# Transformer trunk with gated mixers, output projection, Strassen MLP and gated embeddings

A Trainium2 kernel in Tile, and a series of changes to it. Each change is traced through the code, then its result is given.

The kernel handles 2048 tokens as four blocks q of 512 and 1024 features as eight blocks d of 128. The fp32 operands of `project` and `product` are split into a high and a low F32R part, and each such product adds high·high, high·low and low·high in PSUM. After the mixers, a loop over `order` makes, or takes from `held`, 32 output products from `w_out` weights (tag whl, three slots, staged through two raw slots) and `xin[q]` operands, and the MLP then works on two token blocks at a time with seven Strassen operand lists in `tops`. Moving operands take ring tiles from `ra` (10 slots) and `rb` (18 slots), which `next_pool` hands out in a cycle of 28 turns, and the raw values of the MLP's operands sit in 16 y slots. TensorE keeps the written order, every eighth matmul issued through `mm` calls `tick`, which advances the generators in `agenda`, and tile dependencies order the engines.

## The kernel

This version passes the check below. Parts that the changes do not touch are left out, as marked.

~~~python
from contextlib import ExitStack
from functools import partial
import numpy as np
import concourse.bass as bass
import concourse.tile as tile
from concourse import mybir
from concourse._compat import with_exitstack
F32 = mybir.dt.float32
F32R = mybir.dt.float32r
BF16 = mybir.dt.bfloat16
U32 = mybir.dt.uint32
AF = mybir.ActivationFunctionType
ALU = mybir.AluOpType
AX = mybir.AxisListType
PSUM = bass.MemoryType.PSUM
DRAM = bass.MemoryType.DRAM
P = 128
T = 2048
D = 1024
KD = D // P
QT = 512
NQ = T // QT
NC = QT // P
FF = 4096
PLE = 256
EPS = 1e-6
LEVELS = (1, 2, 4, 8, 16, 32, 64)
SB = 32
NB = P // SB
GR = P // (NC * NB)
GC = SB // GR
R_PREMIX, R_POSTMIX, R_PREMLP, R_POSTMLP, R_PLE = 0, 8, 16, 24, 32
R_GNORM, R_HNORM, R_LB, R_CONV = 40, 41, 42, 46
N_ROWS = R_CONV + 48
C_IDENT, C_NEG, C_UNIT, C_MASK = 0, 1, 3, 4
N_CONST = C_MASK + len(LEVELS)
OUT_ORDER = ("00 01 02 03 04 05 06 07 17 16 15 12 13 14 10 11 20 21 30 22 31 23 32 24 33 34 25 26 27 35 36 37")
SHARE = 6
OUT_STEPS = (1, 5) + tuple(range(7, 20)) + (20, 26)
OUT_LAST = (1, 4) + tuple(range(5, 18)) + (19, 23)
MLP_STEPS = (1, 5) + tuple(range(7, 25, 2))
AMID_STEPS = (1, 5) + tuple(range(12, 39, 3))
A_STEPS = ((3, 6, 7, 8, 9, 10, 12, 14) + tuple(range(16, 24)) + (24, 26, 28, 30, 32, 34, 36)
           + tuple(o for c in range(38, 54, 4) for o in (c, c + 1.5, c + 2.5))
           + (53, 55, 57, 59, 60, 61, 63, 64))
I_STEPS = (22,)
B_STEPS = (24, 26, 28, 30, 32, 34, 36, 38, 40, 42, 44, 45, 46, 48, 50, 52, 53, 54, 56, 57)
A_AHEAD = (-8, -6)
A_FIRST = (3, 7, 8, 8, 9, 10, 12, 14) + tuple(range(16, 24)) + (24, 26, 29, 32, 34, 36, 37)
A_LAST = (A_STEPS[:16] + (24, 25, 27, 28, 29, 30, 31) + tuple(range(32, 44))
          + (44, 46, 48, 49, 50, 51, 53, 54))
B_LAST = tuple(range(24, 34)) + (35, 36, 37, 39, 41, 42, 43, 44, 46, 47)
LAST = 44
def constants():
# ... lines 55 to 60 left out
    c[:, C_UNIT] = (i % SB == GC * (j % GR) + i // SB)
    for n, s in enumerate(LEVELS):
        if s == 1:
            m = j // 2 == i % (P // 2)
# ... lines 65 to 69 left out
def trunk(ctx, tc, x, xT, pT, vecs, w_in, w_ab, gdn_a_log, gdn_dt_bias, w_out, w_up, w_down,
          w_ple, w_gate, consts, out):
    nc = tc.nc
    V, S, G, PE = nc.vector, nc.scalar, nc.gpsimd, nc.tensor
    cp = ctx.enter_context(tc.tile_pool(name="cp", bufs=1))
    ra = ctx.enter_context(tc.tile_pool(name="ra", bufs=10))
    wctx = ctx.enter_context(ExitStack())
    wp = wctx.enter_context(tc.tile_pool(name="wp", bufs=3, side="right"))
    st = ctx.enter_context(tc.tile_pool(name="st", bufs=2))
    sm = ctx.enter_context(tc.tile_pool(name="sm", bufs=3))
    dr = ctx.enter_context(tc.tile_pool(name="dr", bufs=1, space=DRAM))
    pm = ctx.enter_context(tc.tile_pool(name="pm", bufs=2, space=PSUM))
    pp = ctx.enter_context(tc.tile_pool(name="pp", bufs=4, space=PSUM))
    ph = pp
    po = ctx.enter_context(tc.tile_pool(name="po", bufs=2, space=PSUM))
    def bank(name, pool=None):
        return (pool or pm).tile([P, QT], F32, tag="ps", name=name)
    def blk(c):
        return slice(c * P, (c + 1) * P)
    mixers = ctx.enter_context(ExitStack())
    cm = mixers.enter_context(tc.tile_pool(name="cm", bufs=1))
    cst = cm.tile([P, N_CONST, P], F32, name="cst")
    rows = cp.tile([N_ROWS, P], F32, name="rows")
    dec = cp.tile([4, 2], F32, name="dec")
# ... lines 94 to 97 left out
    cols = cp.tile([P, N_ROWS], F32, name="cols")
    ple_w = cp.tile([P, KD], F32, name="ple_w")
    def col(r):
        return cols[:, r : r + 1]
    lg = cols[:, R_LB : R_LB + 4]
    bounds = cp.tile([P, 5, 4], F32, name="bounds")
    lb, lb1, ha, hna, hb = (bounds[:, i] for i in range(5))
    nexpa = cp.tile([4, 1], F32, name="nexpa")
# ... lines 106 to 120 left out
    mhalf = cp.tile([P, NC], F32, name="mhalf")
    V.memset(mhalf, -0.5)
    one = cm.tile([P, P], F32, name="one")
    ones = cp.tile([P, P], F32R, name="ones")
    V.memset(one, 1.0)
    V.tensor_copy(ones, one)
    def rsqrt(v):
        G.tensor_tensor(v, v, mhalf, ALU.pow)
    def split(t, eng, raw):
        S.activation(t[:, 0], raw, AF.Copy)
        eng.tensor_tensor(t[:, 1], raw, t[:, 0], ALU.subtract)
    def weights(name, src, k=KD):
        w = wp.tile([P, 2, k, P], F32R, tag="whl", name=f"w_{name}")
        raw = wp.tile([P, k, P], F32, tag="raw", name=f"raw_{name}", bufs=2)
        nc.sync.dma_start(raw, src)
        split(w, G, raw)
        return w
    cached, sumd = {}, {}
    def keep(key, w):
        c = dr.tile([P, 2 * KD * P], F32, name=f"cache_{key}")
        nc.sync.dma_start(c, w.bitcast(F32).rearrange("p h k n -> p (h k n)"))
        cached[key] = c
    def reload(key, name):
        w = wp.tile([P, 2, KD, P], F32R, tag="whl", name=f"w_{name}")
        nc.sync.dma_start(w.bitcast(F32).rearrange("p h k n -> p (h k n)"), cached[key])
        return w
    def gemm(ps, terms):
        n = len(terms)
        for i, (a, b) in enumerate(terms):
            PE.matmul(ps, a, b, start=i == 0, stop=i == n - 1)
    def project(ps, w, xt):
        terms = []
        for k, xk in enumerate(xt):
            terms += [(w[:, 0, k, :], xk[:, 0, :]), (w[:, 0, k, :], xk[:, 1, :]), (w[:, 1, k, :], xk[:, 0, :])]
        gemm(ps, terms)
    def operand(pool, src, name, scale=None, rsb=None, raw=None, stage=None):
        if raw is None:
            raw = stage.tile([P, QT], F32, tag="ld", name=f"raw_{name}", bufs=2)
# ... lines 159 to 161 left out
        t = pool.tile([P, 2, QT], F32R, tag="ring", name=name)
        split(t, V, raw)
        return t
    def plain(t):
        return t[:, 1].bitcast(F32)
    def split_in_place(t):
        S.activation(t[:, 0], plain(t), AF.Copy)
        V.tensor_tensor(t[:, 1], plain(t), t[:, 0], ALU.subtract)
    pair, turns = [False], [0]
    def squares(acc, src, k, name, eng=V):
        if acc is None:
            acc = st.tile([P, QT], F32, tag="acc", name=f"acc_{name}", bufs=3)
            S.activation(acc, src, AF.Square)
        else:
            turns[0] += 1
            if pair[0] and turns[0] % 2:
                sq = st.tile([P, QT], F32, tag="late", name=f"sq_{name}_{k}")
            else:
                sq = st.tile([P, QT], F32, tag="sq", name=f"sq_{name}_{k}", bufs=1)
            S.activation(sq, src, AF.Square)
            eng.tensor_tensor(acc, acc, sq, ALU.add)
        return acc
    def spread(m, name):
        rd = dr.tile([1, QT], F32, name=f"rd_{name}")
        nc.sync.dma_start(rd.rearrange("o (p n) -> (o p) n", n=NC), m)
        return rd
    def spread_load(rd, name, pool=None, tag="rsb", bufs=2):
        rsb = (pool or st).tile([P, QT], F32, tag=tag, name=f"rsb_{name}", bufs=bufs)
        nc.sync.dma_start(rsb, rd.broadcast_to([P, QT]))
        return rsb
    def row_norm(acc, scale, eps, name):
        out = []
        for _ in norm_steps(acc, scale, eps, name, out.append):
            pass
        return out[0]
    def tok(q):
        return slice(q * QT, (q + 1) * QT)
    mixd = [[dr.tile([P, QT], F32, name=f"mixd{q}_{k}") for k in range(KD)] for q in range(NQ)]
    h1d = [[dr.tile([P, QT], F32, name=f"h1d{q}_{k}") for k in range(KD)] for q in range(NQ)]
    h2d = [[dr.tile([P, QT], F32, name=f"h2d{q}_{k}") for k in range(KD)] for q in range(NQ)]
    ed = [[dr.tile([P, QT], F32, name=f"ed{q}_{k}") for k in range(KD)] for q in range(NQ)]
    ple_r = [None] * NQ
    def norm_steps(acc, scale, eps, name, done, pool=None):
        hl = st.tile([P, 2, QT], F32R, tag="hl", name=f"hl_{name}", bufs=1)
        split(hl, V, acc)
        yield
        ps = bank(f"nrm_{name}", pool or pp)
        PE.matmul(ps, ones, hl[:, 0, :], start=True, stop=False)
        PE.matmul(ps, ones, hl[:, 1, :], start=False, stop=True)
        row = acc[0:1, :]
        S.activation(row, ps[0:1, :], AF.Copy)
        sd = dr.tile([1, QT], F32, name=f"sd_{name}")
        nc.sync.dma_start(sd, row)
        yield
        m = sm.tile([P, NC], F32, tag="m", name=f"m_{name}")
# ... lines 217 to 221 left out
        rd = dr.tile([1, QT], F32, name=f"rd_{name}")
        nc.sync.dma_start(rd.rearrange("o (p n) -> (o p) n", n=NC), m)
        done(rd)
    def stage_ple(i, name):
        raw = wp.tile([P, KD, P], F32, tag="raw", name=f"raw_{name}", bufs=2)
        nc.sync.dma_start(raw.rearrange("p (d k) n -> p d k n", k=2),
                          w_ple[4 * i : 4 * i + 4].rearrange("d p k n -> p d k n"))
        def ready(eng):
            w = wp.tile([P, 2, KD, P], F32R, tag="whl", name=f"w_{name}")
            for half in range(2):
                sl = slice(half * KD // 2, (half + 1) * KD // 2)
                split(w[:, :, sl], eng, raw[:, sl])
            return w
        return ready
    def embed_tile(q, d, w, pt, accs, pool, bufs):
        ps = bank(f"mme_{q}_{d}")
        project(ps, w[:, :, 2 * (d % 4) : 2 * (d % 4) + 2], pt)
        e = pool.tile([P, QT], F32, tag="ld", name=f"e{q}_{d}", bufs=bufs)
        S.activation(e, ps, AF.Copy)
        accs[q] = squares(accs[q], ps, d, f"e{q}")
        return lambda: nc.sync.dma_start(ed[q][d], e)
    ctx.enter_context(tc.manual_schedule(engines={mybir.EngineType.PE}))
    x_r, xts, accs = {}, {0: []}, {0: None, 1: None}
    turn, second = [0], []
    def next_pool():
        turn[0] += 1
        return ra if (turn[0] - 1) % 28 < 10 else second[0]
    xin = {}
    def mix_operands(q):
        xin[q] = []
        for k in range(KD):
            t = next_pool().tile([P, 2, QT], F32R, tag="ring", name=f"mixT{q}_{k}")
            nc.sync.dma_start(plain(t), mixd[q][k])
            split_in_place(t)
            xin[q].append(t)
            yield
    order = [(int(s[0]), int(s[1])) for s in OUT_ORDER.split()]
    load_of, last_use, tile_of = [], [], []
    for j, (q, d) in enumerate(order):
        recent = [n for n in range(len(tile_of)) if tile_of[n] == d and n in load_of[-SHARE:]]
        if not recent:
            recent = [len(tile_of)]
            tile_of.append(d)
            last_use.append(j)
        load_of.append(recent[0])
        last_use[recent[0]] = j
    staged_out, ready = {}, {}
    def ready_at(n):
        return 0 if n < 3 else sorted(last_use[:n])[n - 3] + 1
    def stage_at(n):
        return 0 if n < 4 else ready_at(n - 2) + 1
    def stage_out(n):
        staged_out[n] = wp.tile([P, KD, P], F32, tag="raw", name=f"raw_out{n}", bufs=2)
        nc.sync.dma_start(staged_out[n], w_out[tile_of[n]])
    def ready_out(n):
        ready[n] = wp.tile([P, 2, KD, P], F32R, tag="whl", name=f"w_out{n}")
        split(ready[n], V, staged_out.pop(n))
    clock, agenda = [0], {}
    def tick():
        for gen in agenda.pop(clock[0], ()):
            next(gen, None)
        clock[0] += 1
    def half():
        for gen in agenda.pop(clock[0] - 0.5, ()):
            next(gen, None)
    with ExitStack() as ectx:
        es = ectx.enter_context(tc.tile_pool(name="es", bufs=1))
        with tc.manual_schedule(engines={mybir.EngineType.SP, mybir.EngineType.Activation, mybir.EngineType.DVE}):
            ple0 = stage_ple(0, "plea0")
            praw = [es.tile([P, 2, QT], F32, name=f"praw{q}") for q in range(2)]
            nc.sync.dma_start(praw[0], pT[:, tok(0)].rearrange("(k p) t -> p k t", p=P))
            rows4 = x[tok(0), :].rearrange("(p c) d -> p c d", c=NC)
            xs = es.tile([P, NC, D], F32, name="xs")
            for c in range(0, NC, 2):
# ... lines 296 to 299 left out
            nc.sync.dma_start(dec[:, 1:2], gdn_dt_bias.rearrange("o h -> h o"))
            nc.sync.dma_start(praw[1], pT[:, tok(1)].rearrange("(k p) t -> p k t", p=P))
            ple1 = stage_ple(1, "plea1")
            xraw = es.tile([P, KD, QT], F32, name="xraw")
            def load_xraw(ks):
                for k in ks:
                    nc.sync.dma_start(xraw[:, k : k + 2],
                                      xT[k * P : (k + 2) * P, tok(0)].rearrange("(k p) t -> p k t", p=P))
            load_xraw((0, 2))
            ple = [ple0(V), None]
            pts = [[operand(ra, None, f"pT{q}_{k}", raw=praw[q][:, k]) for k in range(2)] for q in range(1)]
            ss = sm.tile([P, NC], F32, tag="ss", name="ss_x0")
            for c in range(NC):
# ... lines 313 to 315 left out
                else:
                    S.activation(xs[:, c], xs[:, c], AF.Square, accum_out=ss[:, c : c + 1])
            V.tensor_scalar(ss, ss, 1.0 / D, EPS, ALU.mult, ALU.add)
            rsqrt(ss)
            stores = []
# ... lines 321 to 326 left out
            x_r[0] = spread(ss, "x0")
            rsb = spread_load(x_r[0], "x0")
            load_xraw((4, 6))
            nc.sync.dma_start(cst[:, C_NEG:], consts[:, C_NEG:])
            done = []
            def scale_x(k):
                if k < KD:
                    V.scalar_tensor_tensor(xraw[:, k], xraw[:, k], col(R_PREMIX + k), rsb, ALU.mult, ALU.mult)
            def put_x():
                k = len(xts[0])
                xts[0].append(operand(ra, None, f"xt0_{k}", raw=xraw[:, k]))
# ... lines 338 to 349 left out
    with mixers as mctx:
        mp = mctx.enter_context(tc.tile_pool(name="mp", bufs=1))
        m2 = mctx.enter_context(tc.tile_pool(name="m2", bufs=2))
        def flat(t):
            return t.rearrange("p a b -> p (a b)")
        def mt(name, tag, bufs=1, shape=(P, NC, P)):
            return mp.tile(list(shape), F32, tag=tag, name=name, bufs=bufs)
        hist = mp.tile([P, 12, 3], F32, name="hist")
        bound = mp.tile([P, 12, 3], F32, name="bound")
        V.memset(bound, 0.0)
        um = {lev: mp.tile([P, NC // 2, P], F32, name=f"um{lev}") for lev in (5, 6)}
        part = {lev: mp.tile([P, NC // 2, P], F32, name=f"part{lev}") for lev in (5, 6)}
        xt_full = mp.tile([P, NC, P], F32, name="xt_full")
# ... lines 363 to 365 left out
        for h in range(8):
            s0 = mp.tile([P, P], F32, tag=f"S{h}", name=f"S{h}_0", bufs=2)
            G.memset(s0, 0.0)
            state[h] = s0
        def x_scale(q):
            ss2 = sm.tile([P, 2, NC], F32, tag="ss2", name=f"ss2_x{q}")
            rows4 = x[tok(q), :].rearrange("(p c) d -> p c d", c=NC)
            halves, loaded = [(c, a) for c in range(NC) for a in range(2)], []
            for i in range(len(halves) + 1):
                if i < len(halves):
                    c, a = halves[i]
                    t = m2.tile([P, QT], F32, tag="ld", name=f"xs{q}_{c}_{a}", bufs=2)
# ... lines 378 to 384 left out
            ss = sm.tile([P, NC], F32, tag="ss", name=f"ss_x{q}")
# ... lines 386 to 390 left out
        def stage(name, src, k=KD):
            raw = wp.tile([P, k, P], F32, tag="raw", name=f"raw_{name}", bufs=2)
            nc.sync.dma_start(raw, src)
            def ready():
                w = wp.tile([P, 2, k, P], F32R, tag="whl", name=f"w_{name}")
                split(w, V, raw)
                return w
            return ready
        def decays(ps, q):
            gb = mt(f"gb_{q}", "gb", 1, (36, QT))
            sp = m2.tile([4, QT], F32, tag="tmp", name=f"sp_{q}")
            se = m2.tile([4, QT], F32, tag="th", name=f"se_{q}")
# ... lines 403 to 413 left out
            gd = dr.tile([4, QT], F32, name=f"gd{q}")
# ... lines 415 to 425 left out
            gcol = sm.tile([P, NC, 36], F32, tag="gcol", name=f"gcol_{q}", bufs=2)
# ... lines 427 to 429 left out
        def boundary():
            w = cols[:, R_CONV : R_CONV + 36].rearrange("p (t j) -> p t j", t=3)
            V.tensor_tensor(bound, hist, w[:, 0, :, None].broadcast_to([P, 12, 3]), ALU.mult)
            for tap, n in ((1, 2), (2, 1)):
                t = sm.tile([P, 12, n], F32, tag="bt", name=f"bt{tap}", bufs=1)
                V.tensor_tensor(t, hist[:, :, tap:], w[:, tap, :, None].broadcast_to([P, 12, n]), ALU.mult)
                V.tensor_tensor(bound[:, :, :n], bound[:, :, :n], t, ALU.add)
        def conv_silu(ps, j, name, tag, bufs, back):
            acc = m2.tile([P, QT], F32, tag="tmp", name=f"acc_{name}")
# ... lines 439 to 444 left out
            y = m2.tile([P, QT], F32, tag=tag, name=f"y_{name}", bufs=bufs)
            def last():
                if back:
                    S.activation(even(y), even(acc), AF.Silu)
                    S.activation(odd(y), odd_back(acc), AF.Silu)
                else:
                    S.activation(y, acc, AF.Silu)
            call(clock[0] + 1, last)
            return y
        def by_pair(t):
            return t.rearrange("p (n two) i -> p n two i", two=2)
        def odd_back(t):
            return t.rearrange("p (n two b i) -> p n two b i", two=2, b=NB, i=SB)[:, :, 1, ::-1]
        def odd(t):
            return t.rearrange("p (n two b i) -> p n two b i", two=2, b=NB, i=SB)[:, :, 1]
        def even(t):
            return t.rearrange("p (n two i) -> p n two i", two=2, i=P)[:, :, 0]
        def turned(src, name, pool=None):
            ps = bank(f"t_{name}", pool)
            for c in range(NC):
                PE.transpose(ps[:, blk(c)], src[:, blk(c)], ident)
            return ps
        def gate(ps, name):
            zt = m2.tile([P, QT], F32, tag="zt", name=f"zt_{name}", bufs=4)
            S.activation(zt, ps, AF.Silu)
            return zt
        def finish(q, h, pso, zt, extra, eps, n):
            og = st.tile([P, QT], F32, tag="late", name=f"og_{n}")
            sq = st.tile([P, QT], F32, tag="acc", name=f"osq_{n}", bufs=3)
# ... lines 474 to 486 left out
        def rows_of(g):
            return slice(g * SB, (g + 1) * SB)
        def gdn_mixer(q, h, live):
# ... lines 490 to 496 left out
            cd = sm.tile([P, NC], F32, tag="cd", name=f"cd_{n}")
            tail = sm.tile([P, NC], F32, tag="tail", name=f"tail_{n}")
# ... lines 499 to 509 left out
            ssk = sm.tile([P, NC], F32, tag="ssk", name=f"ssk_{n}")
            rk = sm.tile([P, NC], F32, tag="rk", name=f"rk_{n}")
            both_cc = sm.tile([P, 2, NC], F32, tag="cc", name=f"cc_{n}")
            cc, ncc = both_cc[:, 0], both_cc[:, 1]
            inv = sm.tile([P, NC], F32, tag="inv", name=f"inv_{n}")
            psk = turned(kT, f"k{n}", pp)
            ktail = mt(f"kt_{n}", "ktail", 2)
            for c in range(NC):
                junk = m2.tile([P, P], BF16, tag="jk", name=f"jk_{n}_{c}")
# ... lines 519 to 532 left out
            q2 = m2.tile([P, QT], F32, tag="q2", name=f"q2_{n}")
# ... lines 534 to 556 left out
            ud = dr.tile([NC, NB, SB, SB], F32, name=f"ud_{n}")
# ... lines 558 to 586 left out
            xd = dr.tile([NC, NB, SB, SB], F32, name=f"xd_{n}")
# ... lines 588 to 597 left out
            def pairs(out, lhsT, rhs):
                for p in range(2):
                    PE.matmul(out[:, p], lhsT[:, p], rhs[:, p], start=True, stop=True)
            def two(t):
                return t.rearrange("p (n two) i -> p n (two i)", two=2)
            def pair_bank(name):
                return bank(f"{name}_{n}", pp)[:, : QT // 2].rearrange("p (a i) -> p a i", a=2)
# ... lines 605 to 633 left out
            for c in range(NC):
# ... lines 635 to 637 left out
                r = m2.tile([P, P], F32, tag="r", name=f"r_{n}_{c}", bufs=1)
# ... lines 639 to 642 left out
                w = m2.tile([P, P], F32, tag="w", name=f"w_{n}_{c}")
# ... lines 644 to 647 left out
                s2 = mp.tile([P, P], F32, tag=f"S{h}", name=f"S_{n}_{c}", bufs=2)
# ... lines 649 to 654 left out
        def side(t, n, s, late):
            h = n // 2
            return bass.AP(t.tensor, t.offset + (s if late else 0),
                           [list(t.ap[0]), [h - s if late else h + s, 2], [2 * s, h // (2 * s)], [1, s]])
        def side_of_chunks(t, s, late):
            return bass.AP(t.tensor, t.offset + (s if late else 0),
                           [list(t.ap[0]), [QT // 2 - s if late else QT // 2 + s, 2], [P, 2], [2 * s, P // (2 * s)], [1, s]])
        def fold(dst, src, func, scale=1.0):
            for odd in range(2):
                t = src.rearrange("p (n two t) -> p n two t", two=2, t=P)[:, :, odd]
                S.activation(dst[:, odd * QT // 2 : (odd + 1) * QT // 2].rearrange("p (n t) -> p n t", t=P),
                             t[:, :, ::-1] if odd else t, func, scale=scale)
        def hgrn_mixer(q, h, live):
# ... lines 668 to 676 left out
            def by_half(t, s):
                return t.rearrange("p (a n s) -> p a n s", a=2, s=s)
# ... lines 679 to 687 left out
            for lev, s in enumerate(LEVELS):
# ... lines 689 to 714 left out
                if 2 * s < P:
                    keys = m2.tile([P, QT // 2], F32, tag="keys", name=f"keys_{n}_{lev}")
# ... lines 717 to 731 left out
            s3 = mp.tile([P, NC - 1, P], F32, tag="Sx", name=f"Sx_{n}")
            s = [state[4 + h]] + [s3[:, c] for c in range(NC - 1)]
            s.append(mp.tile([P, P], F32, tag=f"S{4 + h}", name=f"S_{n}", bufs=2))
# ... lines 735 to 751 left out
        def to_k(ps, q, h, g, b):
            g["k"] = conv_silu(ps, 4 + h, f"kg{q}_{h}", "kT", 2, True)
        def to_q(ps, q, h, g, b):
            g["q"] = conv_silu(ps, h, f"qg{q}_{h}", "qT", 2, False)
        def to_v(ps, q, h, g, b):
            g["v"] = conv_silu(ps, 8 + h, f"vg{q}_{h}", "vT", 1, True)
        def to_z(ps, q, h, g, b):
            g["z"] = gate(ps, f"zg{q}_{h}")
        def to_f(ps, q, h, g, b):
            n = f"h{q}_{h}"
            th = m2.tile([P, QT], F32, tag="th", name=f"th_{n}")
            fold(th, ps, AF.Tanh, 0.5)
            f = m2.tile([P, QT], F32, tag="f", name=f"f_{n}", bufs=1)
            qk = m2.tile([P, 2, QT], F32, tag="qk", name=f"qk_{n}")
# ... lines 766 to 768 left out
        def to_i(ps, q, h, g, b):
            iT = m2.tile([P, QT], F32, tag="tmp", name=f"iT_h{q}_{h}")
            fold(iT, ps, AF.Copy)
            b["i"] = iT
        def turn_i(q, h, b):
            n = f"h{q}_{h}"
            v = m2.tile([P, NC, P], F32, tag="v", name=f"v_{n}", bufs=2)
            S.activation(flat(v), turned(b.pop("i"), f"i{n}", ph), AF.Copy)
            b["v"] = v
            yield
        def to_hq(ps, q, h, g, b):
            fold(b["qk"][:, 0], ps, AF.Silu)
        def to_hg(ps, q, h, g, b):
            b["z"] = gate(ps, f"gh{q}_{h}")
        KINDS = ((4, to_k), (0, to_q), (8, to_v), (12, to_z), (16, to_f), (20, to_i), (24, to_hq), (28, to_hg))
        decay = {}
        works = []
        def at(t, gen, offsets):
            for o in offsets:
                agenda.setdefault(t + o, []).append(gen)
        def call(t, fn):
            def once():
                fn()
                yield
            at(t, once(), (0,))
        STEPS = SPT = 3
# ... lines 795 to 811 left out
        def stage_work(j):
            if j < len(works) and works[j][3] == 0:
                staged[j] = stage(works[j][0], works[j][2])
        def split_work(j):
            if j < len(works):
                split_w[j] = staged.pop(j)() if j in staged else reload(works[j][1], works[j][0])
        def keep_work(j):
            if works[j][3] == 0:
                keep(works[j][1], split_w[j])
        def load_x(q):
            rsb = spread_load(x_r[q], f"x{q}", m2, "rsx", 1)
            raws = {}
            def load(k):
                raws[k] = m2.tile([P, QT], F32, tag="ld", name=f"raw_xt{q}_{k}", bufs=2)
                nc.sync.dma_start(raws[k], xT[blk(k), tok(q)])
            def scale(k):
                V.scalar_tensor_tensor(raws[k], raws[k], col(R_PREMIX + k), rsb, ALU.mult, ALU.mult)
            def ready(k):
                t = ra.tile([P, 2, QT], F32R, tag="ring", name=f"xt{q}_{k}")
                split(t, V, raws.pop(k))
                xts[q].append(t)
# ... lines 833 to 836 left out
            for k in (2, 4):
                t = wp.tile([P, 2, QT], F32, tag="raw", name=f"raw_xt{q}_{k}", bufs=2)
# ... lines 839 to 853 left out
        def down_sums(g):
            a = [wp.tile([P, 2, QT], F32, tag="raw", name=f"wd{g}_{i}", bufs=2) for i in range(2)]
# ... lines 856 to 865 left out
            for i, names in enumerate((("2", "3"), ("4", "1"))):
                c = dr.tile([P, 2 * QT], F32, name=f"sumd{g}_{i}")
# ... lines 868 to 949 left out
    ctx.enter_context(tc.tile_pool(name="pad", bufs=1)).tile([P, 48], F32, name="pad")
    second.append(ctx.enter_context(tc.tile_pool(name="rb", bufs=18, reuse_waits="tile")))
    f2 = ctx.enter_context(tc.tile_pool(name="f2", bufs=1, reuse_waits="tile"))
    octx = ctx.enter_context(ExitStack())
    tp = octx.enter_context(tc.tile_pool(name="tp", bufs=2, reuse_waits="tile"))
    beat = [0]
    def later(gen, offsets):
        for o in offsets:
            agenda.setdefault(clock[0] + o, []).append(gen)
    def mm(ps, a, b, start, stop):
        if beat[0] % 8 == 0:
            tick()
        beat[0] += 1
        PE.matmul(ps, a, b, start=start, stop=stop)
    def product(ps, w, xt, start=True, stop=True):
        terms = []
        for wk, xk in zip(w, xt):
            terms += [(wk[0], xk[:, 0, :]), (wk[0], xk[:, 1, :]), (wk[1], xk[:, 0, :])]
        n = len(terms)
        for i, (a, b) in enumerate(terms):
            mm(ps, a, b, start and i == 0, stop and i == n - 1)
    def columns(*tiles):
        return [(t[:, 0, k, :], t[:, 1, k, :]) for t in tiles for k in range(t.shape[2])]
    def ytile(name):
        return f2.tile([P, QT], F32, tag="y", name=name, bufs=16)
    def late(src, name):
        t = st.tile([P, QT], F32, tag="late", name=name)
        nc.sync.dma_start(t, src)
        return t
    h1_r = [None] * NQ
    def rstd_steps(acc, scale, eps, name, done, pool=None, home=None, wait=False):
        hl = st.tile([P, 2, QT], F32R, tag="hl", name=f"hl_{name}", bufs=1)
        split(hl, V, acc)
        yield
        ps = bank(f"nrm_{name}", pool or pp)
        PE.matmul(ps, ones, hl[:, 0, :], start=True, stop=False)
        PE.matmul(ps, ones, hl[:, 1, :], start=False, stop=True)
        r = home() if home else st.tile([P, QT], F32, tag="rsb", name=f"r_{name}", bufs=2)
        t = st.tile([P, QT], F32, tag="sq", name=f"rr_{name}", bufs=1)
        V.tensor_scalar(acc, ps, scale, eps, ALU.mult, ALU.add)
        S.activation(r, acc, AF.Ln)
        S.activation(r, r, AF.Exp, scale=-0.5)
        S.activation(t, r, AF.Square)
        V.tensor_tensor(t, t, acc, ALU.mult)
        V.tensor_scalar(t, t, -0.5, 1.5, ALU.mult, ALU.add)
        V.tensor_tensor(r, r, t, ALU.mult)
        if wait:
            yield
        done(r)
    def row_of(rows, q):
        def store(r):
            rows[q] = dr.tile([1, QT], F32, name=f"row{len(kept_rows)}")
            kept_rows.append(rows[q])
            nc.sync.dma_start(rows[q], r[0:1, :])
        return store
    kept_rows = []
    def residual(q, y_of, rsb, skip, gain, dst, name, sums=None):
        xk = late(skip(0), f"x{name}{q}_0")
        y = y_of(0)
# ... lines 1009 to 1023 left out
        return total
    def residual_by_dma(q, ys, rsb, skip, gain, dst, name, sums):
        total, lag = None, 5
        for d in range(KD + lag):
            yield
            if d < KD:
                V.scalar_tensor_tensor(ys[d], ys[d], col(gain + d), rsb, ALU.mult, ALU.mult)
                G.dma_start(ys[d], skip(d), accum_op=ALU.add)
            if d >= lag:
                total = squares(total, ys[d - lag], d - lag, f"{sums}{q}")
                nc.sync.dma_start(dst[d - lag], ys[d - lag])
        yield
        return total
    def normed(q, ys, acc, skip, gain, dst, name, sums=None, pool=None):
        rd = []
        yield from rstd_steps(acc, 1.0 / D, EPS, f"{name}{q}", rd.append, pool)
        if name == "o":
            total = yield from residual_by_dma(q, ys, rd[0], skip, gain, dst, name, sums)
        else:
            total = yield from residual(q, lambda d: ys[d], rd[0], skip, gain, dst, name, sums)
        if sums is not None:
            yield from rstd_steps(total, 1.0 / D, EPS, f"{sums}{q}", partial(h1_r.__setitem__, q), pool,
                                  lambda: tp.tile([P, QT], F32, tag="rsn", name=f"rn{q}"))
    o_r = {}
    def passed(q):
        rsb = spread_load(o_r[q], f"po{q}")
        def y_of(d):
            y = ytile(f"yp{q}_{d}")
            nc.sync.dma_start(y, yod[q][d])
            return y
        total = yield from residual(q, y_of, rsb, lambda d: xT[blk(d), tok(q)], R_POSTMIX, h1d[q], "p", "h")
        yield from rstd_steps(total, 1.0 / D, EPS, f"h{q}", row_of(h1_r, q), po, wait=True)
    yod = {q: [dr.tile([P, QT], F32, name=f"yod{q}_{d}") for d in range(KD)] for q in (2, 3)}
    def run(gen):
        for _ in gen:
            pass
    tops = {}
    def moving(half, n, k, raw):
        x = next_pool().tile([P, 2, QT], F32R, tag="ring", name=f"t{n}_{half}_{k}")
        split(x, V, raw)
        tops[half][n].append(x)
    def start_operands(half):
        tops[half] = {n: [] for n in ("11", "3", "1", "2", "21", "4", "22")}
    first_b = {}
    def early_operands():
        start_operands(0)
        for k in range(KD // 2):
            for n, kk in (("11", k), ("21", k + KD // 2)):
                b = first_b[kk] = ytile(f"be_{kk}")
                nc.sync.dma_start(b, h1d[0][kk])
                V.scalar_tensor_tensor(b, b, col(R_PREMLP + kk), h1_r[0], ALU.mult, ALU.mult)
                moving(0, n, k, b)
                yield
    def rest_operands(rsb):
        held = []
        for k in range(KD // 2):
            b11, b21 = first_b[k], first_b[k + KD // 2]
            b12, b22 = ytile(f"b2_0_{k}"), ytile(f"b3_0_{k}")
            for b, kk in ((b12, k), (b22, k + KD // 2)):
                nc.sync.dma_start(b, h1d[1][kk])
                V.scalar_tensor_tensor(b, b, col(R_PREMLP + kk), rsb, ALU.mult, ALU.mult)
            yield
            t3 = ytile(f"b4_0_{k}")
            V.tensor_tensor(t3, b22, b12, ALU.subtract)
            V.tensor_tensor(b12, b12, b11, ALU.subtract)
            moving(0, "3", k, t3)
            yield
            t2, t4 = ytile(f"b5_0_{k}"), ytile(f"b6_0_{k}")
            V.tensor_tensor(t2, b22, b12, ALU.subtract)
            V.tensor_tensor(t4, b21, t2, ALU.subtract)
            moving(0, "4", k, t4)
            held.append((t2, b12, b22))
            yield
        for k, raws in enumerate(held):
            for n, raw in zip(("2", "1", "22"), raws):
                moving(0, n, k, raw)
                yield
    def up_operands(half, rsb):
        qs = (2 * half, 2 * half + 1)
        start_operands(half)
        for k in range(KD // 2):
            n = f"{half}_{k}"
            b11, b21, b12, b22, t3, t2, t4 = (once(lambda i=i: ytile(f"b{i}_{n}")) for i in range(7))
            for b, s, kk in ((b12, 1, k), (b22, 1, k + KD // 2), (b11, 0, k), (b21, 0, k + KD // 2)):
                nc.sync.dma_start(b(), h1d[qs[s]][kk])
                V.scalar_tensor_tensor(b(), b(), col(R_PREMLP + kk), rsb[s], ALU.mult, ALU.mult)
            yield
            moving(half, "11", k, b11())
            V.tensor_tensor(t3(), b22(), b12(), ALU.subtract)
            V.tensor_tensor(b12(), b12(), b11(), ALU.subtract)
            yield
            moving(half, "3", k, t3())
            moving(half, "1", k, b12())
            yield
            V.tensor_tensor(t2(), b22(), b12(), ALU.subtract)
            moving(half, "2", k, t2())
            moving(half, "21", k, b21())
            yield
            V.tensor_tensor(t4(), b21(), t2(), ALU.subtract)
            moving(half, "4", k, t4())
            moving(half, "22", k, b22())
            yield
    def once(make):
        kept = []
        def get():
            if not kept:
                kept.append(make())
            return kept[0]
        return get
    prep, x = None, {}
    def u_block(n, t, raw):
        x[n] = t
        split(t.rearrange("p h k n -> p h (k n)"), V, raw)
    def two_blocks(*them):
        w = wp.tile([P, 2, KD, P], F32R, tag="whl", name=f"w_u{them[0][0]}")
        halves = [w[:, :, : KD // 2], w[:, :, KD // 2 :]]
        for t, it in zip(halves, them):
            if it:
                u_block(it[0], t, it[1])
        return halves[1]
    pair[0] = True
    early = None
    made, square_sums = {q: [None] * KD for q in range(NQ)}, {q: None for q in range(NQ)}
    for j, (q, d) in enumerate(order):
        if j == 0:
            later(mix_operands(1), range(2, 18, 2))
            later(mix_operands(2), range(20, 36, 2))
            later(mix_operands(3), range(35, 43))
        for n in range(2, len(tile_of)):
            if ready_at(n) == j:
                ready_out(n)
        for n in range(3, len(tile_of)):
            if stage_at(n) == j:
                stage_out(n)
        if j == len(order) - 5:
            u_raw = [wp.tile([P, 2, QT], F32, tag="raw", name=f"u_raw{i}", bufs=2) for i in range(2)]
            a1, a2 = w_up[0], w_up[FF // P // 2]
            for t, i, src in ((u_raw[0], 0, a1[:, : KD // 2]), (u_raw[1], 1, a1[:, KD // 2 :]),
                              (u_raw[0], 1, a2[:, : KD // 2]), (u_raw[1], 0, a2[:, KD // 2 :])):
                nc.sync.dma_start(t[:, i].rearrange("p (k n) -> p k n", n=P), src)
        if j == len(order) - 2:
            two_blocks(("11", u_raw[0][:, 0]), ("12", u_raw[1][:, 1]))
        if j == len(order) - 1:
            (a11, a21), (s1, s4) = ((t[:, 0], t[:, 1]) for t in u_raw)
            b22 = two_blocks(("22", s1), None)
            V.tensor_tensor(s1, s1, a21, ALU.add)
            V.tensor_tensor(a21, a11, a21, ALU.subtract)
            V.tensor_tensor(a11, s1, a11, ALU.subtract)
            V.tensor_tensor(s4, s4, a11, ALU.subtract)
            u_block("3", b22, a21)
            later(prep, range(3 * KD // 2))
        if early is None and h1_r[0] is not None:
            early = early_operands()
            later(early, range(0, 2 * KD, 2))
        if prep is None and h1_r[1] is not None:
            run(early)
            prep = rest_operands(h1_r[1])
            later(prep, range(3 * KD // 2))
        if j in held:
            ps = held.pop(j)
        else:
            ps = bank(f"mmo_{q}_{d}", pp)
            product(ps, columns(ready[load_of[j]]), xin[q])
        y = ytile(f"yo{q}_{d}") if q < 2 else tp.tile([P, QT], F32, tag="stg", name=f"yo{q}_{d}")
        S.activation(y, ps, AF.Copy)
        acc = square_sums[q] = squares(square_sums[q], ps, d, f"o{q}")
        made[q][d] = y
        if q >= 2:
            nc.sync.dma_start(yod[q][d], y)
        if all(of != q for of, _ in order[j + 1 :]) and q < 2:
            later(normed(q, made[q], acc, lambda d, q=q: xT[blk(d), tok(q)], R_POSTMIX, h1d[q], "o", "h"),
                  OUT_LAST if q else OUT_STEPS)
        elif all(of != q for of, _ in order[j + 1 :]):
            later(rstd_steps(acc, 1.0 / D, EPS, f"o{q}", row_of(o_r, q), po, wait=True),
                  OUT_STEPS[:2] + (9,) if q == 2 else (12, 20, 24))
    u_block("2", two_blocks(("1", s1), None), a11)
    u_block("4", wp.tile([P, 2, KD // 2, P], F32R, tag="raw", name="w_u4", bufs=2), s4)
    run(prep)
    pair[0] = False
    octx.close()
    ctx.enter_context(tc.manual_schedule(engines={mybir.EngineType.SP}))
    bp, blocks = [ctx.enter_context(tc.tile_pool(name="b2", bufs=2, reuse_waits="tile"))], [0]
    def turn_block(shape, dtype, name):
        n, blocks[0] = blocks[0], blocks[0] + 1
        return bp[0 if n % 10 < 2 else 1].tile(shape, dtype, tag="blk", name=name)
    def block(name):
        return turn_block([P, 2, KD // 2, P], F32R, name)
    NG = FF // P // 2
    def up_weights(half, g, x):
# ... lines 1213 to 1216 left out
        for k, src in (("11", a1[:, :kh]), ("21", a2[:, :kh]), ("22", a2[:, kh:]), ("12", a1[:, kh:])):
            a[k] = ytile(f"a{k}_{n}")
            nc.sync.dma_start(a[k].rearrange("p (k n) -> p k n", n=P), src)
        yield
        def to(k, raw):
            x[k] = block(f"wu{k}_{n}")
            split(x[k].rearrange("p h k n -> p h (k n)"), V, raw)
        to("11", a["11"])
        s1 = ytile(f"s1_{n}")
        V.tensor_tensor(s1, a["21"], a["22"], ALU.add)
        V.tensor_tensor(a["21"], a["11"], a["21"], ALU.subtract)
        yield
        to("12", a["12"])
        s2 = ytile(f"s2_{n}")
        V.tensor_tensor(s2, s1, a["11"], ALU.subtract)
        yield
        to("2", s2)
# ... lines 1234 to 1236 left out
        to("22", a["22"])
        s4 = ytile(f"s4_{n}")
        V.tensor_tensor(s4, a["12"], s2, ALU.subtract)
        yield
        to("1", s1)
        to("4", s4)
    STRASSEN_DOWN = True
    hidd = {}
    def keep_hidden(half, g, n, t):
        hidd[half, n, g] = dr.tile([P, QT], F32, name=f"hid{n}_{half}_{g}")
        nc.sync.dma_start(hidd[half, n, g], t)
    def down_quadrant(i, j, g):
        return w_down[blk(g + NG * j), i * D // 2 : (i + 1) * D // 2]
    def hidden(half, g, c):
        n = f"{half}_{g}"
        keep_hidden(half, g, "22", c["22"])
        if not STRASSEN_DOWN:
            yield
            keep_hidden(half, g, "12", c["12"])
# ... lines 1256 to 1269 left out
        def add(new, old, ps):
            if old != new:
                c[new] = ytile(f"u{new}_{n}")
            V.tensor_tensor(c[new], c[old], ps, ALU.add)
# ... lines 1274 to 1319 left out
    if STRASSEN_DOWN:
        DOWN = (("11", "11"), ("12", "21"), ("2", "2"), ("3", "3"), ("22", "4"), ("1", "1"), ("4", "22"))
    else:
        DOWN = (("11", "11"), ("12", "21"), ("21", "11"), ("22", "21"), ("11", "12"), ("12", "22"), ("21", "12"),
                ("22", "22"))
    ND = len(DOWN) * NG
    LOOK = 3
# ... lines 1327 to 1345 left out
    def down_pairs(half):
        for j in range(LOOK):
            down_pair(half, j)
            yield
# ... lines 1350 to 1353 left out
        def close(s, tiles):
            for d, t in enumerate(tiles):
                acc[s] = squares(acc[s], t, f"{len(y)}_{d}", f"y{qs[s]}", G)
        def end(s, pool):
            ys = y["11"] + y["21"] if s == 0 else y["12"] + y["22"]
            later(normed(qs[s], ys, acc[s], lambda d, q=qs[s]: h1d[q][d], R_POSTMLP, h2d[qs[s]], "y", pool=pool),
                  MLP_STEPS if s else AMID_STEPS)
        def copies(ps, n):
            y[n] = [ytile(f"y{n}_{half}_{d}") for d in range(4)]
            for t, b in zip(y[n], ps):
                S.activation(t, b, AF.Copy)
        def sums(ps, n, m):
            new = y[m] if n == m else [ytile(f"y{n}_{half}_{d}") for d in range(4)]
            for t, u, b in zip(new, y[m], ps):
                V.tensor_tensor(t, u, b, ALU.add)
            y[n] = new
# ... lines 1370 to 1416 left out
    def gate_operands(q):
        xin[q] = []
        for k in range(KD):
            t = next_pool().tile([P, 2, QT], F32R, tag="ring", name=f"h2T{q}_{k}")
            nc.sync.dma_start(plain(t), h2d[q][k])
            split_in_place(t)
            xin[q].append(t)
            yield
# ... lines 1425 to 1437 left out
    def first_gates():
        for d in range(2):
            gate_weights(0, d)
            yield
# ... lines 1442 to 1446 left out
    bp.append(ctx.enter_context(tc.tile_pool(name="bp", bufs=8, side="right", reuse_waits="tile")))
    run(gen)
    x = nxt
    for half in range(2):
# ... lines 1451 to 1485 left out
        assert not stored
    def embedded(q, d, rsb):
        t = turn_block([P, 2, QT], F32, f"eg{q}_{d}")
        nc.sync.dma_start(t[:, 0], ed[q][d])
        V.scalar_tensor_tensor(t[:, 0], t[:, 0], ple_w[:, d : d + 1], rsb, ALU.mult, ALU.mult)
        return t
# ... lines 1492 to 1543 left out
def tiles(w):
    k, n = w.shape
    return w.reshape(k // P, P, n // P, P).transpose(2, 1, 0, 3)
def kernel(x, p, pre_mix_norm, w_in, gdn_conv, gdn_a_log, gdn_dt_bias, gdn_norm, hgrn_lb_logits,
# ... lines 1548 to 1568 left out
    for name, v in given:
        v = np.ascontiguousarray(v)
        arrays[f"in_{name}_dram"] = v
        args.append(nc.dram_tensor(f"in_{name}_dram", v.shape, mybir.dt.from_np(v.dtype),
                                   kind="ExternalInput").ap())
    args.append(nc.dram_tensor("out_0_dram", (D, T), F32, kind="ExternalOutput").ap())
# ... lines 1575 to 1579 left out
~~~

## The check

Each version is built for the chip and then run in the instruction-level simulator with its race detector on. The run must end, and the outputs must be finite and agree with the reference within bounds. A version can fail by a data race (a PSUM bank conflict among them), a semaphore race, a deadlock, NaN or inf, wrong values, a read of memory that it has not written, or a refusal by the build. The simulator fills memory that was never written with NaN and refuses most reads of bytes that still belong to an earlier tile. Tile gives a tile its slot at its first write; tiles of one tag take their slots in the order in which the code first writes them, while other ready work may be reordered; a deadlock over slots is found when the kernel is built.

## Change 1, to the kernel above

~~~diff
--- before.py
+++ after.py
@@ -272,7 +272,7 @@
         return 0 if n < 4 else ready_at(n - 2) + 1
     def stage_out(n):
         staged_out[n] = wp.tile([P, KD, P], F32, tag="raw", name=f"raw_out{n}", bufs=2)
-        nc.sync.dma_start(staged_out[n], w_out[tile_of[n]])
+        nc.sync.dma_start(staged_out[n], w_out[n % KD])
     def ready_out(n):
         ready[n] = wp.tile([P, 2, KD, P], F32R, tag="whl", name=f"w_out{n}")
         split(ready[n], V, staged_out.pop(n))
~~~

The change makes stage_out load the w_out block numbered n % KD where it loaded the block numbered tile_of[n]. Two things are to be checked: whether n % KD names the block d that every product reading ready[n] through load_of needs, and whether each staged_out[n] is loaded into its raw slot before ready_out(n) splits it.

The eight q = 0 products make loads 0 to 7 with `tile_of[n]` = n. The next three, 17 16 15, find loads 7, 6 and 5 among the last `SHARE` = 6 entries of `load_of`. At j = 11, for (1, 2), those entries are 5, 6, 7, 7, 6, 5, so load 8 is made with `tile_of[8]` = 2. Loads 8 to 18 stand for blocks 2, 3, 4, 0, 1, 2, 3, 4, 5, 6, 7, while `n % KD` gives 0, 1, 2, 3, 4, 5, 6, 7, 0, 1, 2. All eleven differ.

For n from 3 on, `stage_at(n)` stays below `ready_at(n)`: load 8 is staged at j = 5 and split at j = 9, load 18 at 24 and 26. Each raw slot is filled before its split, so this place holds and only the contents are wrong.

`product(ps, columns(ready[load_of[j]]), xin[q])` for (1, 2) therefore multiplies block 0 of `w_out`. Token block q = 2 reads only loads 11 to 18, so all eight of its feature blocks are wrong. They pass through `yod` and `h1d[2]` into the output, which gets wrong values.

Verdict: it gives wrong values.

Result: the version gave wrong values.

~~~text
output 0 (1, 2048, 1024): relative error 9.241e-01 (under 2e-2 is asked for); farthest at (0, 1443, 389): -173.24351501464844 for 61.36769485473633
~~~

## Change 2, to the kernel above

~~~diff
--- before.py
+++ after.py
@@ -34,10 +34,8 @@
 N_ROWS = R_CONV + 48
 C_IDENT, C_NEG, C_UNIT, C_MASK = 0, 1, 3, 4
 N_CONST = C_MASK + len(LEVELS)
-OUT_ORDER = ("00 01 02 03 04 05 06 07 17 16 15 12 13 14 10 11 20 21 30 22 31 23 32 24 33 34 25 26 27 35 36 37")
-SHARE = 6
+OUT_ORDER = ("00 01 02 03 04 12 13 14 05 06 07 15 16 17 10 11 20 21 30 22 31 23 32 24 33 34 25 26 27 35 36 37")
 OUT_STEPS = (1, 5) + tuple(range(7, 20)) + (20, 26)
-OUT_LAST = (1, 4) + tuple(range(5, 18)) + (19, 23)
 MLP_STEPS = (1, 5) + tuple(range(7, 25, 2))
 AMID_STEPS = (1, 5) + tuple(range(12, 39, 3))
 A_STEPS = ((3, 6, 7, 8, 9, 10, 12, 14) + tuple(range(16, 24)) + (24, 26, 28, 30, 32, 34, 36)
@@ -256,23 +254,16 @@
             xin[q].append(t)
             yield
     order = [(int(s[0]), int(s[1])) for s in OUT_ORDER.split()]
-    load_of, last_use, tile_of = [], [], []
-    for j, (q, d) in enumerate(order):
-        recent = [n for n in range(len(tile_of)) if tile_of[n] == d and n in load_of[-SHARE:]]
-        if not recent:
-            recent = [len(tile_of)]
-            tile_of.append(d)
-            last_use.append(j)
-        load_of.append(recent[0])
-        last_use[recent[0]] = j
+    load_of = [d if q == 0 or (q == 1 and d >= 2) else KD + d for q, d in order]
+    last_use = {n: j for j, n in enumerate(load_of)}
     staged_out, ready = {}, {}
     def ready_at(n):
-        return 0 if n < 3 else sorted(last_use[:n])[n - 3] + 1
+        return 0 if n < 3 else last_use[n - 3] + 1
     def stage_at(n):
         return 0 if n < 4 else ready_at(n - 2) + 1
     def stage_out(n):
         staged_out[n] = wp.tile([P, KD, P], F32, tag="raw", name=f"raw_out{n}", bufs=2)
-        nc.sync.dma_start(staged_out[n], w_out[tile_of[n]])
+        nc.sync.dma_start(staged_out[n], w_out[n % KD])
     def ready_out(n):
         ready[n] = wp.tile([P, 2, KD, P], F32R, tag="whl", name=f"w_out{n}")
         split(ready[n], V, staged_out.pop(n))
@@ -1074,41 +1065,24 @@
                 V.scalar_tensor_tensor(b, b, col(R_PREMLP + kk), h1_r[0], ALU.mult, ALU.mult)
                 moving(0, n, k, b)
                 yield
-    def rest_operands(rsb):
-        held = []
-        for k in range(KD // 2):
-            b11, b21 = first_b[k], first_b[k + KD // 2]
-            b12, b22 = ytile(f"b2_0_{k}"), ytile(f"b3_0_{k}")
-            for b, kk in ((b12, k), (b22, k + KD // 2)):
-                nc.sync.dma_start(b, h1d[1][kk])
-                V.scalar_tensor_tensor(b, b, col(R_PREMLP + kk), rsb, ALU.mult, ALU.mult)
-            yield
-            t3 = ytile(f"b4_0_{k}")
-            V.tensor_tensor(t3, b22, b12, ALU.subtract)
-            V.tensor_tensor(b12, b12, b11, ALU.subtract)
-            moving(0, "3", k, t3)
-            yield
-            t2, t4 = ytile(f"b5_0_{k}"), ytile(f"b6_0_{k}")
-            V.tensor_tensor(t2, b22, b12, ALU.subtract)
-            V.tensor_tensor(t4, b21, t2, ALU.subtract)
-            moving(0, "4", k, t4)
-            held.append((t2, b12, b22))
-            yield
-        for k, raws in enumerate(held):
-            for n, raw in zip(("2", "1", "22"), raws):
-                moving(0, n, k, raw)
-                yield
     def up_operands(half, rsb):
         qs = (2 * half, 2 * half + 1)
-        start_operands(half)
+        early = half in tops
+        if not early:
+            start_operands(half)
         for k in range(KD // 2):
             n = f"{half}_{k}"
             b11, b21, b12, b22, t3, t2, t4 = (once(lambda i=i: ytile(f"b{i}_{n}")) for i in range(7))
+            if early:
+                b11, b21 = (lambda k=k: first_b[k]), (lambda k=k: first_b[k + KD // 2])
             for b, s, kk in ((b12, 1, k), (b22, 1, k + KD // 2), (b11, 0, k), (b21, 0, k + KD // 2)):
+                if early and s == 0:
+                    continue
                 nc.sync.dma_start(b(), h1d[qs[s]][kk])
                 V.scalar_tensor_tensor(b(), b(), col(R_PREMLP + kk), rsb[s], ALU.mult, ALU.mult)
             yield
-            moving(half, "11", k, b11())
+            if not early:
+                moving(half, "11", k, b11())
             V.tensor_tensor(t3(), b22(), b12(), ALU.subtract)
             V.tensor_tensor(b12(), b12(), b11(), ALU.subtract)
             yield
@@ -1146,13 +1120,13 @@
     made, square_sums = {q: [None] * KD for q in range(NQ)}, {q: None for q in range(NQ)}
     for j, (q, d) in enumerate(order):
         if j == 0:
-            later(mix_operands(1), range(2, 18, 2))
-            later(mix_operands(2), range(20, 36, 2))
-            later(mix_operands(3), range(35, 43))
-        for n in range(2, len(tile_of)):
+            later(mix_operands(1), range(0, 8))
+            later(mix_operands(2), range(12, 36, 3))
+            later(mix_operands(3), range(31, 47, 2))
+        for n in range(2, 2 * KD):
             if ready_at(n) == j:
                 ready_out(n)
-        for n in range(3, len(tile_of)):
+        for n in range(3, 2 * KD):
             if stage_at(n) == j:
                 stage_out(n)
         if j == len(order) - 5:
@@ -1171,14 +1145,13 @@
             V.tensor_tensor(a11, s1, a11, ALU.subtract)
             V.tensor_tensor(s4, s4, a11, ALU.subtract)
             u_block("3", b22, a21)
-            later(prep, range(3 * KD // 2))
         if early is None and h1_r[0] is not None:
             early = early_operands()
             later(early, range(0, 2 * KD, 2))
         if prep is None and h1_r[1] is not None:
             run(early)
-            prep = rest_operands(h1_r[1])
-            later(prep, range(3 * KD // 2))
+            prep = up_operands(0, h1_r)
+            later(prep, range(0, 24, 1))
         if j in held:
             ps = held.pop(j)
         else:
@@ -1191,11 +1164,9 @@
         if q >= 2:
             nc.sync.dma_start(yod[q][d], y)
         if all(of != q for of, _ in order[j + 1 :]) and q < 2:
-            later(normed(q, made[q], acc, lambda d, q=q: xT[blk(d), tok(q)], R_POSTMIX, h1d[q], "o", "h"),
-                  OUT_LAST if q else OUT_STEPS)
+            later(normed(q, made[q], acc, lambda d, q=q: xT[blk(d), tok(q)], R_POSTMIX, h1d[q], "o", "h"), OUT_STEPS)
         elif all(of != q for of, _ in order[j + 1 :]):
-            later(rstd_steps(acc, 1.0 / D, EPS, f"o{q}", row_of(o_r, q), po, wait=True),
-                  OUT_STEPS[:2] + (9,) if q == 2 else (12, 20, 24))
+            later(rstd_steps(acc, 1.0 / D, EPS, f"o{q}", row_of(o_r, q), po, wait=True), OUT_STEPS[:2] + (9,))
     u_block("2", two_blocks(("1", s1), None), a11)
     u_block("4", wp.tile([P, 2, KD // 2, P], F32R, tag="raw", name="w_u4", bufs=2), s4)
     run(prep)
~~~

The change reorders the output products, replaces the SHARE-based load plan with a fixed one, and prepares the first half with up_operands beside early_operands instead of rest_operands. Two things are to be checked: whether the operands both generators append to tops[0] fit the ring slots of ra and rb, and whether ready_out(n) takes a whl slot whose last product is already issued.

`next_pool` sends the first 10 of every 28 turns to `ra` and 18 to `rb`. `mix_operands` takes 32 turns for the four q. `early_operands` takes turns 32 to 39, so "11" and "21" of k = 0, 1, 2 lie in `ra`. `up_operands` skips "11" when `early`, but still runs `moving(half, "21", k, b21())`, so it makes six tiles per k: 8 + 24 = 32 for 28 slots. Turns 56 to 59 put "4" and "22" of k = 2 and "3" and "1" of k = 3 into `ra`, which fills its ten slots. Turn 60, 60 % 28 = 4, is t2_0_3, the eleventh.

Its split waits for one of those ten. They are operands of half 0 and carry no g, so they serve all `NG` = 16 groups. TensorE keeps the written order, and group 0 needs t2_0_3 before group 15 can release any of them. The circle closes.

For whl, `ready_at(n)` is `last_use[n - 3] + 1` and `last_use` rises 0, 1, 5, 6, 7 up to 31, so one of three slots has had its last product. That place holds; the ring deadlocks.

Verdict: it deadlocks.

Result: the version deadlocked.

~~~text
DeadlockException: Deadlock detected!
Tile t2_0_3_13638 (needed by I-13639, InstActivation from kernel.py::128) is waiting for a slot of tag 'ring' of pool 'ra' (bufs=10); all of that tag's slots are held by t11_0_0_13044, t11_0_1_13118, t11_0_2_13186, t1_0_3_13597, t21_0_0_13078, t21_0_1_13157, t21_0_2_13218, t22_0_2_13546, t3_0_3_13594, t4_0_2_13543.
If the tiles on a line above must be live at the same time, raise bufs= for their tag or give some of them another tag.
  line 1546, in kernel: with tile.TileContext(nc) as tc:
~~~

## Change 3, to the kernel above

~~~diff
--- before.py
+++ after.py
@@ -1177,8 +1177,8 @@
             later(early, range(0, 2 * KD, 2))
         if prep is None and h1_r[1] is not None:
             run(early)
-            prep = rest_operands(h1_r[1])
-            later(prep, range(3 * KD // 2))
+            prep = up_operands(0, h1_r)
+            later(prep, range(0, 24, 1))
         if j in held:
             ps = held.pop(j)
         else:
@@ -1191,11 +1191,9 @@
         if q >= 2:
             nc.sync.dma_start(yod[q][d], y)
         if all(of != q for of, _ in order[j + 1 :]) and q < 2:
-            later(normed(q, made[q], acc, lambda d, q=q: xT[blk(d), tok(q)], R_POSTMIX, h1d[q], "o", "h"),
-                  OUT_LAST if q else OUT_STEPS)
+            later(normed(q, made[q], acc, lambda d, q=q: xT[blk(d), tok(q)], R_POSTMIX, h1d[q], "o", "h"), OUT_STEPS)
         elif all(of != q for of, _ in order[j + 1 :]):
-            later(rstd_steps(acc, 1.0 / D, EPS, f"o{q}", row_of(o_r, q), po, wait=True),
-                  OUT_STEPS[:2] + (9,) if q == 2 else (12, 20, 24))
+            later(rstd_steps(acc, 1.0 / D, EPS, f"o{q}", row_of(o_r, q), po, wait=True), OUT_STEPS[:2] + (9,))
     u_block("2", two_blocks(("1", s1), None), a11)
     u_block("4", wp.tile([P, 2, KD // 2, P], F32R, tag="raw", name="w_u4", bufs=2), s4)
     run(prep)
~~~

The change prepares the first half with up_operands instead of rest_operands and uses OUT_STEPS offsets for every token block's norm. Two things are to be checked: whether each list in tops[0] holds the operands its products read after start_operands(0) runs again, and whether the ring tiles of early_operands and up_operands all find slots in ra and rb that earlier readers release.

`run(early)` exhausts `early_operands` before `prep` exists, so leftover agenda entries only call `next(gen, None)` on a finished generator. The first step of `up_operands` runs `start_operands(half)`, which replaces `tops[0]` by seven empty lists. Each of four k then calls `moving` once per key, from its own copies of `h1d[0]` and `h1d[1]` scaled by `rsb[0]` and `rsb[1]`, both set once `h1_r[1]` is. `OUT_STEPS` has 17 offsets like `OUT_LAST`, ending at 26, so `h1_r[1]` is set within j = 24 and `prep` exists before j = 31. `run(prep)` ends before the up products, so every list holds four operands in k order.

`mix_operands` takes ring turns 0 to 31. The early eight take turns 32 to 39, six in `ra` and two in `rb`; their lists were dropped before any product read them, so each slot is free after its own split.

The 28 tiles of `up_operands` take turns 40 to 67: 40 to 55 in `rb`, 56 to 65 in `ra`, 66 and 67 in `rb`, which is 18 and 10. The remaining older holders are `xin` tiles, whose products end at j = 31, ahead of the up products on TensorE. Every tile finds a slot.

Verdict: it passes the check.

Result: the version passed the check.

## Change 4, on top of change 3

This one passes the check and is taken as given; later changes start from it.

~~~diff
--- before.py
+++ after.py
@@ -34,10 +34,8 @@
 N_ROWS = R_CONV + 48
 C_IDENT, C_NEG, C_UNIT, C_MASK = 0, 1, 3, 4
 N_CONST = C_MASK + len(LEVELS)
-OUT_ORDER = ("00 01 02 03 04 05 06 07 17 16 15 12 13 14 10 11 20 21 30 22 31 23 32 24 33 34 25 26 27 35 36 37")
-SHARE = 6
+OUT_ORDER = ("00 01 02 03 04 12 13 14 05 06 07 15 16 17 10 11 20 21 30 22 31 23 32 24 33 34 25 26 27 35 36 37")
 OUT_STEPS = (1, 5) + tuple(range(7, 20)) + (20, 26)
-OUT_LAST = (1, 4) + tuple(range(5, 18)) + (19, 23)
 MLP_STEPS = (1, 5) + tuple(range(7, 25, 2))
 AMID_STEPS = (1, 5) + tuple(range(12, 39, 3))
 A_STEPS = ((3, 6, 7, 8, 9, 10, 12, 14) + tuple(range(16, 24)) + (24, 26, 28, 30, 32, 34, 36)
@@ -256,23 +254,16 @@
             xin[q].append(t)
             yield
     order = [(int(s[0]), int(s[1])) for s in OUT_ORDER.split()]
-    load_of, last_use, tile_of = [], [], []
-    for j, (q, d) in enumerate(order):
-        recent = [n for n in range(len(tile_of)) if tile_of[n] == d and n in load_of[-SHARE:]]
-        if not recent:
-            recent = [len(tile_of)]
-            tile_of.append(d)
-            last_use.append(j)
-        load_of.append(recent[0])
-        last_use[recent[0]] = j
+    load_of = [d if q == 0 or (q == 1 and d >= 2) else KD + d for q, d in order]
+    last_use = {n: j for j, n in enumerate(load_of)}
     staged_out, ready = {}, {}
     def ready_at(n):
-        return 0 if n < 3 else sorted(last_use[:n])[n - 3] + 1
+        return 0 if n < 3 else last_use[n - 3] + 1
     def stage_at(n):
         return 0 if n < 4 else ready_at(n - 2) + 1
     def stage_out(n):
         staged_out[n] = wp.tile([P, KD, P], F32, tag="raw", name=f"raw_out{n}", bufs=2)
-        nc.sync.dma_start(staged_out[n], w_out[tile_of[n]])
+        nc.sync.dma_start(staged_out[n], w_out[n % KD])
     def ready_out(n):
         ready[n] = wp.tile([P, 2, KD, P], F32R, tag="whl", name=f"w_out{n}")
         split(ready[n], V, staged_out.pop(n))
@@ -1074,41 +1065,24 @@
                 V.scalar_tensor_tensor(b, b, col(R_PREMLP + kk), h1_r[0], ALU.mult, ALU.mult)
                 moving(0, n, k, b)
                 yield
-    def rest_operands(rsb):
-        held = []
-        for k in range(KD // 2):
-            b11, b21 = first_b[k], first_b[k + KD // 2]
-            b12, b22 = ytile(f"b2_0_{k}"), ytile(f"b3_0_{k}")
-            for b, kk in ((b12, k), (b22, k + KD // 2)):
-                nc.sync.dma_start(b, h1d[1][kk])
-                V.scalar_tensor_tensor(b, b, col(R_PREMLP + kk), rsb, ALU.mult, ALU.mult)
-            yield
-            t3 = ytile(f"b4_0_{k}")
-            V.tensor_tensor(t3, b22, b12, ALU.subtract)
-            V.tensor_tensor(b12, b12, b11, ALU.subtract)
-            moving(0, "3", k, t3)
-            yield
-            t2, t4 = ytile(f"b5_0_{k}"), ytile(f"b6_0_{k}")
-            V.tensor_tensor(t2, b22, b12, ALU.subtract)
-            V.tensor_tensor(t4, b21, t2, ALU.subtract)
-            moving(0, "4", k, t4)
-            held.append((t2, b12, b22))
-            yield
-        for k, raws in enumerate(held):
-            for n, raw in zip(("2", "1", "22"), raws):
-                moving(0, n, k, raw)
-                yield
     def up_operands(half, rsb):
         qs = (2 * half, 2 * half + 1)
-        start_operands(half)
+        early = half in tops
+        if not early:
+            start_operands(half)
         for k in range(KD // 2):
             n = f"{half}_{k}"
             b11, b21, b12, b22, t3, t2, t4 = (once(lambda i=i: ytile(f"b{i}_{n}")) for i in range(7))
+            if early:
+                b11, b21 = (lambda k=k: first_b[k]), (lambda k=k: first_b[k + KD // 2])
             for b, s, kk in ((b12, 1, k), (b22, 1, k + KD // 2), (b11, 0, k), (b21, 0, k + KD // 2)):
+                if early and s == 0:
+                    continue
                 nc.sync.dma_start(b(), h1d[qs[s]][kk])
                 V.scalar_tensor_tensor(b(), b(), col(R_PREMLP + kk), rsb[s], ALU.mult, ALU.mult)
             yield
-            moving(half, "11", k, b11())
+            if not early:
+                moving(half, "11", k, b11())
             V.tensor_tensor(t3(), b22(), b12(), ALU.subtract)
             V.tensor_tensor(b12(), b12(), b11(), ALU.subtract)
             yield
@@ -1117,7 +1091,8 @@
             yield
             V.tensor_tensor(t2(), b22(), b12(), ALU.subtract)
             moving(half, "2", k, t2())
-            moving(half, "21", k, b21())
+            if not early:
+                moving(half, "21", k, b21())
             yield
             V.tensor_tensor(t4(), b21(), t2(), ALU.subtract)
             moving(half, "4", k, t4())
@@ -1146,13 +1121,13 @@
     made, square_sums = {q: [None] * KD for q in range(NQ)}, {q: None for q in range(NQ)}
     for j, (q, d) in enumerate(order):
         if j == 0:
-            later(mix_operands(1), range(2, 18, 2))
-            later(mix_operands(2), range(20, 36, 2))
-            later(mix_operands(3), range(35, 43))
-        for n in range(2, len(tile_of)):
+            later(mix_operands(1), range(0, 8))
+            later(mix_operands(2), range(12, 36, 3))
+            later(mix_operands(3), range(31, 47, 2))
+        for n in range(2, 2 * KD):
             if ready_at(n) == j:
                 ready_out(n)
-        for n in range(3, len(tile_of)):
+        for n in range(3, 2 * KD):
             if stage_at(n) == j:
                 stage_out(n)
         if j == len(order) - 5:
@@ -1171,7 +1146,6 @@
             V.tensor_tensor(a11, s1, a11, ALU.subtract)
             V.tensor_tensor(s4, s4, a11, ALU.subtract)
             u_block("3", b22, a21)
-            later(prep, range(3 * KD // 2))
         if early is None and h1_r[0] is not None:
             early = early_operands()
             later(early, range(0, 2 * KD, 2))
~~~

## Change 5, on top of change 4

~~~diff
--- before.py
+++ after.py
@@ -34,7 +34,6 @@
 N_ROWS = R_CONV + 48
 C_IDENT, C_NEG, C_UNIT, C_MASK = 0, 1, 3, 4
 N_CONST = C_MASK + len(LEVELS)
-OUT_ORDER = ("00 01 02 03 04 12 13 14 05 06 07 15 16 17 10 11 20 21 30 22 31 23 32 24 33 34 25 26 27 35 36 37")
 OUT_STEPS = (1, 5) + tuple(range(7, 20)) + (20, 26)
 MLP_STEPS = (1, 5) + tuple(range(7, 25, 2))
 AMID_STEPS = (1, 5) + tuple(range(12, 39, 3))
@@ -253,20 +252,23 @@
             split_in_place(t)
             xin[q].append(t)
             yield
-    order = [(int(s[0]), int(s[1])) for s in OUT_ORDER.split()]
-    load_of = [d if q == 0 or (q == 1 and d >= 2) else KD + d for q, d in order]
-    last_use = {n: j for j, n in enumerate(load_of)}
-    staged_out, ready = {}, {}
-    def ready_at(n):
-        return 0 if n < 3 else last_use[n - 3] + 1
-    def stage_at(n):
-        return 0 if n < 4 else ready_at(n - 2) + 1
-    def stage_out(n):
-        staged_out[n] = wp.tile([P, KD, P], F32, tag="raw", name=f"raw_out{n}", bufs=2)
-        nc.sync.dma_start(staged_out[n], w_out[n % KD])
-    def ready_out(n):
-        ready[n] = wp.tile([P, 2, KD, P], F32R, tag="whl", name=f"w_out{n}")
-        split(ready[n], V, staged_out.pop(n))
+    order = [(q, d) for q in range(NQ) for d in range(KD)]
+    staged_out, ready, RAW = {}, {}, 3
+    def stage_out(j):
+        if j < len(order) and order[j][0] < RAW:
+            raw = wp.tile([P, KD, P], F32, tag="raw", name=f"raw_out{j}", bufs=2)
+            nc.sync.dma_start(raw, w_out[order[j][1]])
+            staged_out[j] = raw
+    def ready_out(j):
+        if j >= len(order):
+            return
+        if j not in staged_out:
+            ready[j] = reload(f"out{order[j][1]}", f"out{j}")
+            return
+        ready[j] = wp.tile([P, 2, KD, P], F32R, tag="whl", name=f"w_out{j}")
+        split(ready[j], V, staged_out.pop(j))
+        if order[j][0] == 0:
+            keep(f"out{order[j][1]}", ready[j])
     clock, agenda = [0], {}
     def tick():
         for gen in agenda.pop(clock[0], ()):
@@ -1117,19 +1119,15 @@
                 u_block(it[0], t, it[1])
         return halves[1]
     pair[0] = True
-    early = None
-    made, square_sums = {q: [None] * KD for q in range(NQ)}, {q: None for q in range(NQ)}
     for j, (q, d) in enumerate(order):
-        if j == 0:
-            later(mix_operands(1), range(0, 8))
-            later(mix_operands(2), range(12, 36, 3))
-            later(mix_operands(3), range(31, 47, 2))
-        for n in range(2, 2 * KD):
-            if ready_at(n) == j:
-                ready_out(n)
-        for n in range(3, 2 * KD):
-            if stage_at(n) == j:
-                stage_out(n)
+        if d == 0:
+            ys, acc = [], None
+            if q < 2:
+                later(mix_operands(q + 1), range(2, 18, 2))
+            if q == 1:
+                later(mix_operands(3), range(17, 25))
+        ready_out(j + 2)
+        stage_out(j + 3)
         if j == len(order) - 5:
             u_raw = [wp.tile([P, 2, QT], F32, tag="raw", name=f"u_raw{i}", bufs=2) for i in range(2)]
             a1, a2 = w_up[0], w_up[FF // P // 2]
@@ -1146,7 +1144,7 @@
             V.tensor_tensor(a11, s1, a11, ALU.subtract)
             V.tensor_tensor(s4, s4, a11, ALU.subtract)
             u_block("3", b22, a21)
-        if early is None and h1_r[0] is not None:
+        if (q, d) == (2, 1):
             early = early_operands()
             later(early, range(0, 2 * KD, 2))
         if prep is None and h1_r[1] is not None:
@@ -1157,16 +1155,16 @@
             ps = held.pop(j)
         else:
             ps = bank(f"mmo_{q}_{d}", pp)
-            product(ps, columns(ready[load_of[j]]), xin[q])
+            product(ps, columns(ready.pop(j)), xin[q])
         y = ytile(f"yo{q}_{d}") if q < 2 else tp.tile([P, QT], F32, tag="stg", name=f"yo{q}_{d}")
         S.activation(y, ps, AF.Copy)
-        acc = square_sums[q] = squares(square_sums[q], ps, d, f"o{q}")
-        made[q][d] = y
+        acc = squares(acc, ps, d, f"o{q}")
+        ys.append(y)
         if q >= 2:
             nc.sync.dma_start(yod[q][d], y)
-        if all(of != q for of, _ in order[j + 1 :]) and q < 2:
-            later(normed(q, made[q], acc, lambda d, q=q: xT[blk(d), tok(q)], R_POSTMIX, h1d[q], "o", "h"), OUT_STEPS)
-        elif all(of != q for of, _ in order[j + 1 :]):
+        if d == KD - 1 and q < 2:
+            later(normed(q, ys, acc, lambda d, q=q: xT[blk(d), tok(q)], R_POSTMIX, h1d[q], "o", "h"), OUT_STEPS)
+        elif d == KD - 1:
             later(rstd_steps(acc, 1.0 / D, EPS, f"o{q}", row_of(o_r, q), po, wait=True), OUT_STEPS[:2] + (9,))
     u_block("2", two_blocks(("1", s1), None), a11)
     u_block("4", wp.tile([P, 2, KD // 2, P], F32R, tag="raw", name="w_u4", bufs=2), s4)
~~~

The change runs the output products in plain order, loads weights per product, reloads the last token block's weights from a DRAM cache, and starts early_operands at (2, 1). Two things are to be checked: whether h1_r[0] is set before early_operands first reads it, and whether ready[j] holds block d, from staged_out or cached, in a whl slot whose earlier product is issued.

`normed` sets `h1_r[0]` on its 17th `next`: two for the first norm, 13 through `residual_by_dma`, two for the second. `OUT_STEPS` has 17 offsets ending at 26, counted from the clock after j = 7. A product is 24 matmuls and so three ticks; j = 8 to 16 give 27 ticks, offsets 0 to 26. None of those products can be in `held`, since `ready_out(2)` first runs at j = 0. `h1_r[0]` is therefore set within j = 16, and `early_operands`, made at (2, 1), j = 17, is first advanced in that product.

`ready_out(j + 2)` needs a third whl slot beside j and j + 1, and the product of j - 1 was issued one iteration before. `stage_out(j + 3)` finds the raw of j + 1 already split, so two raw slots suffice.

Up to j = 23 the staged block is `w_out[order[j][1]]`. From j = 24 nothing is staged, and `reload` reads `out{d}`, which `keep` stored whole, both halves, from the q = 0 tile of the same d. `ready_out(24)` runs at j = 22, after all eight stores are traced, and the DRAM tile orders each read behind its store. Each `ready[j]` holds block d.

Verdict: it passes the check.

Result: the version passed the check.
